# A change to a kernel

A Trainium2 kernel in Tile. Each change is traced through the code before it is run; then its result is given, and at the end why.

## The inputs

From the reference program:

~~~python
D_MODEL = 1024
BATCH = 1
SEQ = 512
DEPTH = 2
CTX_LEN = 256
GRID_W = 64
HEAD_DIM = 64
ROPE_THETA = 10000.0
QBLK = 128
EPS = 1e-6
A_HEADS = (D_MODEL // 2) // HEAD_DIM
A_KV_HEADS = A_HEADS // 4
A_WIDTH = A_HEADS * HEAD_DIM
B_WIDTH = D_MODEL - A_WIDTH
CONV_WIDTH = 31
AB_IN = A_WIDTH + 2 * A_KV_HEADS * HEAD_DIM + 2 * B_WIDTH
C_HEADS = (D_MODEL // 2) // HEAD_DIM
C_KV_HEADS = C_HEADS // 4
C_WIDTH = C_HEADS * HEAD_DIM
WINDOW = 128
D_WIDTH = D_MODEL - C_WIDTH
POOL_SIZES = (2, 4, 8, 16)
POOL_GROUP_WIDTH = D_WIDTH // len(POOL_SIZES)
CD_IN = C_WIDTH + 2 * C_KV_HEADS * HEAD_DIM + D_WIDTH
N_EXPERT_GROUPS = 4
EXPERTS_PER_GROUP = 8
N_EXPERTS = N_EXPERT_GROUPS * EXPERTS_PER_GROUP
TOP_K_INNER = 2
D_EXPERT = D_MODEL // 2
MOE_BLOCK = 128
kernel_name = 'hybrid_dit_gqa_conformer_swa_pool_hmoe'
~~~

The reference program's inputs, by name, type and shape:

~~~text
x: float32 [1, 512, 1024]
c: float32 [1, 1024]
ctx: float32 [1, 256, 1024]
c_ctx: float32 [1024]
mod_w: float32 [2, 1024, 6144]
mod_b: float32 [2, 6144]
ln1_g: float32 [2, 1024]
ln2_g: float32 [2, 1024]
w_in_ab: float32 [1, 1024, 1792]
w_out_ab: float32 [1, 1024, 1024]
q_norm_a: float32 [1, 64]
k_norm_a: float32 [1, 64]
conv_w: float32 [1, 31, 512]
conv_b: float32 [1, 512]
conv_ln_g: float32 [1, 512]
conv_ln_b: float32 [1, 512]
w_in_cd: float32 [1, 1024, 1280]
w_out_cd: float32 [1, 1024, 1024]
q_norm_c: float32 [1, 64]
k_norm_c: float32 [1, 64]
sink_c: float32 [1, 8]
pool_w: float32 [1, 4, 128, 128]
pool_scale: float32 [1, 512]
rt_grp_w: float32 [2, 1024, 4]
rt_grp_b: float32 [2, 4]
rt_exp_w: float32 [2, 1024, 32]
rt_exp_b: float32 [2, 32]
ex_gate: float32 [2, 32, 1024, 512]
ex_up: float32 [2, 32, 1024, 512]
ex_down: float32 [2, 32, 512, 1024]
~~~

## The kernel

This version passes the check below. Parts that the changes do not touch are left out, as marked.

~~~python
from contextlib import ExitStack
import concourse.bass as bass
import concourse.tile as tile
from concourse import mybir
from concourse._compat import with_exitstack
F32 = mybir.dt.float32
F32R = mybir.dt.float32r
BF = mybir.dt.bfloat16
I32 = mybir.dt.int32
AF = mybir.ActivationFunctionType
OP = mybir.AluOpType
AX = mybir.AxisListType
# ... lines 13 to 16 left out
D = 1024
KT = D // 128
NX, NC = 512, 256
XT, CT = NX // 128, NC // 128
NTK = NX + NC
TT = XT + CT
EPS = 1e-6
NE, NG, EPG, FE = 32, 4, 8, 512
# ... lines 25 to 38 left out
def const_layout():
    cols, off = {}, 0
    for name, n in (("id", 128), ("s2", 2), ("iota", 256),
# ... lines 42 to 48 left out
def hybrid_dit_kernel(ctx: ExitStack, tc: tile.TileContext, a, out, dbg=None):
# ... lines 50 to 54 left out
    keep = ctx.enter_context(tc.tile_pool(name="keep", bufs=1))
# ... lines 56 to 89 left out
    def X(t):
        return Xs[t]
    def x_tiles(*ts):
        if 0 in ts:
            xa = keep.tile([128, XT, D], F32, tag="X0", name="X0", bufs=1)
            Xs.update((t, xa[:, t, :]) for t in range(XT))
        for t in range(XT, TT):
            if t in ts:
                Xs[t] = keep.tile([128, D], F32, tag=f"X{t}", name=f"X{t}", bufs=1)
# ... lines 99 to 124 left out
    def tok(t):
        return slice(t * 128, (t + 1) * 128)
    def gemv(l, ch, w):
# ... lines 128 to 134 left out
        rows = keep.tile([128, 512], F32, tag="mrows", name="mrows", bufs=1)
        nc.vector.tensor_copy(rows, ps)
        def finish():
            pt = sm("mpt")
            for b in range(4):
                nc.tensor.matmul(pt[:, 2 * b:2 * b + 2], rows[:, b * 128:(b + 1) * 128], C("s2"), start=True, stop=True)
# ... lines 141 to 149 left out
    rowD = [{n: dram.tile([2, D], F32, name=f"row{n}{l}") for n in ("g1", "A2", "B2", "g2")} for l in range(2)]
# ... lines 151 to 166 left out
    def row_bcast(l, name, r, dst):
        nc.sync.dma_start(dst, rowD[l][name][r:r + 1, :].to_broadcast([128, D]))
# ... lines 169 to 178 left out
    def rstd_of(work, src, junk):
        return rpow(work, square_sum(work, src, junk), 1, 1.0 / D)
    class Split:
# ... lines 182 to 187 left out
        def high(self, t):
            hi = pages.new("wh", F32R)
            nc.scalar.activation(hi, t, AF.Copy)
            self.parts[0].append(hi)
        def low(self, t, eng=nc.vector):
            lo = pages.new("wl", F32R)
            eng.tensor_tensor(lo, t, self.parts[0][len(self.parts[1])].bitcast(F32), OP.subtract)
            self.parts[1].append(lo)
# ... lines 196 to 220 left out
    def qk_norm(l, t, ps, withq, v, work, room=None, fill=lambda n: None):
# ... lines 222 to 234 left out
        nc.scalar.activation(v[:, t, :], ps[:, 640:768], AF.Copy)
        ss = work.tile([128, 10], F32, tag="qss", name="qss", bufs=2)
        nc.vector.tensor_reduce(ss[:, :nh], t1[:, :nh, :], AX.X, OP.add)
# ... lines 238 to 241 left out
    def qk_rotate(l, t, n0, qn, W, mid):
# ... lines 243 to 262 left out
        if withq:
            nc.scalar.activation(qs[:, :, 0, :].bitcast(F32R), qn[:, 0:8, :], AF.Copy)
        nc.scalar.activation(ks[:, :, 0:2, :].bitcast(F32R), kn, AF.Copy)
        if withq:
            nc.vector.tensor_tensor(qs[:, :, 1, :].bitcast(F32R), qn[:, 0:8, :], qs[:, :, 0, :], OP.subtract)
        nc.vector.tensor_tensor(ks[:, :, 2:4, :].bitcast(F32R), kn, ks[:, :, 0:2, :], OP.subtract)
        return qs, ks
    def qk_trans(t, parts, QS, KS):
        qs, ks = parts
        pq = []
        if qs is not None:
            for g in range(2):
# ... lines 275 to 277 left out
                nc.scalar.activation(QS(t)[:, 4 * g:4 * g + 4, :], ps.rearrange("p (j n) -> p j n", j=4), AF.Copy)
# ... lines 279 to 282 left out
    class Attention:
        def __init__(self, l, work, units, QS, KS, v, oT, extra, between=lambda i: None):
# ... lines 285 to 287 left out
            for i in range(n + 2):
# ... lines 289 to 317 left out
                if q:
                    nc.scalar.activation(self.out(q["j"], q["t"]), q["o"][:, 0:128], AF.Copy)
# ... lines 320 to 324 left out
        def scores(self, u):
# ... lines 326 to 334 left out
            u["span"] = slice(k0, 768)
# ... lines 336 to 349 left out
        def maxi(self, u, h):
            nm = u["nm"][:, h:h + 1]
            nc.vector.tensor_reduce(nm, u["S"][h][:, u["span"]], AX.X, OP.max, negate=True)
# ... lines 353 to 369 left out
        def trans(self, u):
# ... lines 371 to 373 left out
            for c0 in range(0, 2 * nk, 4):
                ps = sm("ptp")
                n = min(4, 2 * nk - c0)
                for c in range(c0, c0 + n):
                    nc.tensor.transpose(ps[:, (c - c0) * 128:(c - c0 + 1) * 128],
                                        u["P"][c // nk][:, c % nk * 128:(c % nk + 1) * 128], ident)
                u["tp"].append((ps, c0, n))
        def evac(self, u, g):
            if g < len(u["tp"]):
                ps, c0, n = u["tp"][g]
                dst, src = u["pT"][:, c0:c0 + n, :], ps[:, :n * 128].rearrange("p (c n) -> p c n", n=128)
                nc.scalar.activation(dst, src, AF.Copy)
# ... lines 386 to 392 left out
    hD = [dram.tile([NTK, D], F32, name=f"hD{l}") for l in range(2)]
    yD = [dram.tile([NTK * 4, 512], F32, name=f"yD{l}") for l in range(2)]
    A2s = [None, None]
    class OutProj:
        def __init__(self, l, work, tiles, wo, feat, pre_a, pre_b, after_products, router, more):
            self.l, self.work, self.wo, self.feat, self.router = l, work, wo, feat, router
            nt = len(tiles)
            self.f = {}
            self.b = {}
            for r in range(1 - l, -1, -1):
                for name in ("g1", "A2", "B2")[:3 - 2 * l]:
                    b = self.b[name, r] = pages.new(name) if r else work.tile([128, D], F32, name=f"{name}b")
# ... lines 405 to 407 left out
            for i in range(nt):
# ... lines 409 to 413 left out
                if i + 2 < nt:
# ... lines 415 to 417 left out
                if i + 1 < nt:
# ... lines 419 to 433 left out
                if i + 2 < nt:
                    pre_b(tiles[i + 2])
                self.mm(s, S[s], 5, 8)
                if i == nt - 1:
# ... lines 438 to 450 left out
        def parts(self, t):
# ... lines 452 to 455 left out
            for src in self.feat(t):
                n = src.shape[1]
                nc.scalar.activation(fh[:, o:o + n, :], src, AF.Copy)
                nc.vector.tensor_tensor(fl[:, o:o + n, :], src, fh[:, o:o + n, :].bitcast(F32), OP.subtract)
# ... lines 460 to 469 left out
        def chain_a(self, t, s):
            work, r = self.work, 0 if t < XT else 1
            tmp = s["tmp"] = work.tile([128, D], F32, tag="otmp", name="otmp", bufs=1)
            for h in range(2):
                c = slice(h * 512, (h + 1) * 512)
                nc.vector.tensor_tensor(tmp[:, c], s["ps"][:, c], self.b["g1", r][:, c], OP.mult)
                nc.vector.tensor_tensor(X(t)[:, c], X(t)[:, c], tmp[:, c], OP.add)
        def chain_b(self, t, s):
            r = 0 if t < XT else 1
            hT = s["hT"] = self.work.tile([128, KT, 128], F32, tag="h2T", name="h2T", bufs=1)
            for h in range(2):
                tp = sm("h2p")
                for i in range(4):
                    k = h * 4 + i
                    nc.tensor.transpose(tp[:, i * 128:(i + 1) * 128], X(t)[:, k * 128:(k + 1) * 128], ident)
                for i in range(4):
# ... lines 486 to 489 left out
                    else:
                        nc.scalar.activation(hT[:, k, :], src, AF.Copy, scale=g)
            s["rs"] = rstd_of(self.work, X(t), s["tmp"])
# ... lines 493 to 498 left out
        def rows_a(self, t, s, eng):
            s["x2"] = self.work.tile([128, D], F32, tag="x2", name="x2", bufs=1)
            if self.l == 0:
                eng.tensor_tensor(s["x2"], X(t), self.b["A2", 0 if t < XT else 1], OP.mult)
        def rows_b(self, t, s):
# ... lines 504 to 506 left out
            else:
                nc.scalar.activation(x2, X(t), AF.Copy, scale=s["rs"][:, 0:1])
# ... lines 509 to 518 left out
    def proj(ps, h, tk, w, o, n, ks=range(KT)):
        for k in ks:
            for c, (x, p) in enumerate(((0, 0), (0, 1), (1, 0))):
                nc.tensor.matmul(ps[:, o:o + n], h(x, k, tk), w(p, k, 0, n), start=(k == 0 and c == 0),
# ... lines 523 to 550 left out
    class Conv:
# ... lines 552 to 554 left out
        def add(self, ct):
# ... lines 556 to 561 left out
            def ptap(i):
                if i == TAPS - PTAPS:
# ... lines 564 to 566 left out
                    nc.scalar.activation(self.part[ct], glu[:, ct, i:i + CW], AF.Copy, scale=w(i))
                else:
                    t = self.work.tile([128, CW], F32, tag="prod", name="prod", bufs=2)
                    nc.scalar.activation(t, glu[:, ct, i:i + CW], AF.Copy, scale=w(i))
# ... lines 571 to 591 left out
    def mixer_ab(more, after_products):
        with pool_of("m0") as m0:
            pages.add(m0, "M", 4)
            acc = m0.tile([128, 4 * CW], F32, name="acc")
            xn = [pages.new("xn") for _ in range(3)] + [acc[:, i * D:(i + 1) * D] for i in range(3)]
# ... lines 597 to 600 left out
            def ln_a(t, work, tag, bufs):
# ... lines 602 to 610 left out
                nc.vector.tensor_scalar(yn, ps, mv[:, 0:1], rs[:, 0:1], op0=OP.subtract, op1=OP.mult)
# ... lines 612 to 618 left out
            with pool_of("m0r", "right") as mr, pool_of("m0h") as mh:
                hi = mh.tile([128, KT, NTK], F32R, name="hi")
# ... lines 621 to 623 left out
                with pool_of("m0a") as work:
                    last_q, KS = mixer_ab_in(work, xn, hi, v, glu, conv)
                with pool_of("m0b") as work:
                    def last(i):
# ... lines 628 to 631 left out
                    wo = mixer_ab_att(work, lambda t: hi[:, :, tok(t)], KS, v, oT, conv, last_q, last)
# ... lines 633 to 639 left out
        for t in range(TT):
            dump(f"X0{t}", X(t))
        return slot
    def mixer_ab_in(work, xn, hi, v, glu, conv):
        la = keep.tile([128, 5, NTK], F32R, tag="X0", name="la", bufs=1)
        lows = [la[:, k, :] for k in range(5)]
        lows += [keep.tile([128, NTK], F32R, tag=f"X{t}", name=f"l{t}", bufs=1) for t in range(XT, TT)]
        def h(x, k, tk):
            return lows[k][:, tk] if x else hi[:, k, tk]
# ... lines 649 to 675 left out
        def conv_k(k):
# ... lines 677 to 683 left out
            nc.vector.tensor_copy(hi[:, k, :], hf)
            eng = nc.gpsimd if k % 2 else nc.vector
            eng.tensor_tensor(lows[k], hf, hi[:, k, :].bitcast(F32), OP.subtract)
        def mm_u(ct, b, ps, w, ks):
            col = (2 * (ct % 2) + b) * 128
            for k in ks:
                for c, (p, x) in enumerate(((0, 0), (0, 1), (1, 0))):
                    for o, n in ((0, NX), (NX, NC)):
                        nc.tensor.matmul(ps[:, o:o + n], w(p, k, col, 128), h(x, k, slice(o, o + n)),
# ... lines 693 to 761 left out
        for i in range(TT):
# ... lines 763 to 783 left out
            if i > 1:
                qk_trans(seq[i - 2], Q[i - 2], lambda t: hi[:, :, tok(t)], la)
# ... lines 786 to 792 left out
        def last(i):
            qk_trans(seq[i], Q[i], lambda t: hi[:, :, tok(t)], la)
            pages.done(rooms[i])
        return [lambda i=i: last(i) for i in (4, 5)], la
    mods = []
    def mixer_ab_att(work, QS, KS, v, oT, conv, last_q, last):
# ... lines 799 to 805 left out
        def rows():
# ... lines 807 to 811 left out
        def extra(i):
# ... lines 813 to 820 left out
            if i % 2 == 0 and n < len(jobs):
# ... lines 822 to 824 left out
                if n == 4:
                    fin.append(rows)
                if n == 6:
                    fin.append(lambda: mod_rows(0, "g2", modT[:, 0, 40:48, :]))
                if n >= len(jobs) - 2:
                    hh = n - len(jobs) + 2
                    wo[hh] = Split(raw[hh], 512)
                    st.extend((wo[hh], t) for t in raw[hh])
# ... lines 833 to 842 left out
            if len(units) - 2 <= i <= len(units):
                last(i - len(units) + 2)
# ... lines 845 to 863 left out
    class Router:
        def __init__(self, l, nt, pool):
            self.l, self.nt = l, nt
            self.LG = pool.tile([128, nt, 36], F32, name="LG")
            self.O = pool.tile([128, 2 * nt, NE], BF, name="O")
            self.sums = pool.tile([128, NE], BF, name="sums")
            self.rank = pool.tile([128, 2 * nt], F32, name="rank")
            self.m = pool.tile([128, 2, nt], F32, name="m")
# ... lines 872 to 876 left out
        def select(self, t):
            T, LG = self.temp, self.LG[:, t, :]
            gl, el = LG[:, 0:4], LG[:, 4:36].rearrange("p (g e) -> p g e", g=NG)
            gm, sc, g2, pen, em = T(1, "gm"), T(4, "sc"), T(1, "g2"), T(4, "pen"), T(NE, "em")
            nc.vector.tensor_reduce(gm, gl, AX.X, OP.max)
            nc.vector.scalar_tensor_tensor(sc, gl, gm, C("r4"), OP.is_ge, OP.mult)
            nc.vector.tensor_reduce(g2, sc, AX.X, OP.max)
            nc.vector.tensor_scalar(pen, sc, g2, NEG, op0=OP.is_lt, op1=OP.mult)
            nc.vector.tensor_tensor(em.rearrange("p (g e) -> p g e", g=NG), el, pen[:, :, None].to_broadcast([128, NG, EPG]), OP.add)
            for k in range(2):
                m, sc2, b, o = self.m[:, k, t:t + 1], T(NE, "sc2"), T(1, "b"), self.O[:, 2 * t + k, :]
                nc.vector.tensor_reduce(m, em, AX.X, OP.max)
                nc.vector.scalar_tensor_tensor(sc2, em, m, C("r32"), OP.is_equal, OP.mult)
                nc.vector.tensor_reduce(b, sc2, AX.X, OP.max)
                nc.vector.tensor_scalar(o, sc2, b, None, op0=OP.is_equal)
# ... lines 892 to 894 left out
            O2 = self.O[:, 2 * t:2 * t + 2, :]
# ... lines 896 to 899 left out
        def ranks(self, t):
            O2 = self.O[:, 2 * t:2 * t + 2, :]
# ... lines 902 to 908 left out
            rank = self.rank[:, 2 * t:2 * t + 2]
            nc.vector.tensor_reduce(rank, rk, AX.X, OP.add)
            self.eq = self.work.tile([128, 2, 256], BF, tag="r_eq", name="eq", bufs=1)
            for k in range(2):
                nc.vector.tensor_scalar(self.eq[:, k, :], C("iota"), rank[:, k:k + 1], None, op0=OP.is_equal)
# ... lines 914 to 930 left out
        def finish(self):
            val, T = self.val, self.temp
            tk, row = (T(2 * NE, n).rearrange("p (b e) -> p b e", b=2) for n in ("tk", "row"))
            nc.vector.scalar_tensor_tensor(tk, val[:, :, 1, :], 128.0, val[:, :, 0, :], OP.mult, OP.add)
            for q in range(2):
                src = tk[q * 64:(q + 1) * 64].rearrange("p b (g q i) -> p b g q i", g=2, q=2)[:, :, :, q, :]
# ... lines 937 to 945 left out
            nc.vector.scalar_tensor_tensor(sidx, tk, 4.0, row, OP.mult, OP.add)
        def weights(self, work):
            nt, gl = self.nt, self.LG[:, :, 0:4]
            T = lambda shape, name: work.tile([128] + shape, F32, name=name)
            gm, gd, gs, d, ex = T([nt], "wgm"), T([nt, 4], "wgd"), T([nt], "wgs"), T([nt], "wd"), T([nt], "wex")
            nc.vector.tensor_reduce(gm, gl, AX.X, OP.max)
            nc.vector.tensor_tensor(gd, gl, gm[:, :, None].to_broadcast([128, nt, 4]), OP.subtract)
            nc.vector.tensor_tensor(d, self.m[:, 1, :], self.m[:, 0, :], OP.subtract)
            nc.scalar.activation(gd, gd, AF.Exp)
            nc.scalar.activation(ex, d, AF.Exp)
            nc.vector.tensor_reduce(gs, gd, AX.X, OP.add)
            nc.vector.scalar_tensor_tensor(d, ex, 1.0, gs, OP.add, OP.mult)
            nc.vector.reciprocal(wt[:, :nt, 0], d)
            nc.vector.tensor_tensor(wt[:, :nt, 1], wt[:, :nt, 0], ex, OP.mult)
        def slots(self, pool, work):
            nt, val = self.nt, self.val
            self.iota = pool.tile([128, nt * 128], F32, name="iotaf")
            it = work.tile([128, nt * 128], I32, tag="ys", name="iotai", bufs=1)
            nc.gpsimd.iota(it, pattern=[[1, nt * 128]], base=0, channel_multiplier=0)
            nc.gpsimd.tensor_copy(self.iota, it)
            self.tokp = pool.tile([128, 2, NE // 2], F32, name="tokp")
            nc.vector.tensor_copy(self.tokp, gidx)
# ... lines 968 to 970 left out
            ow = work.tile([128, 2 * nt, NE], F32, tag="hi", name="ow", bufs=1)
            nc.vector.tensor_tensor(ow, self.O, wt[:, :nt, :].rearrange("p t k -> p (t k)")[:, :, None].to_broadcast([128, 2 * nt, NE]),
                                    OP.mult)
            ps = sm("wps")
            for b in range(2):
                for i in range(2 * nt):
                    eq = work.tile([128, 128], F32, name="eqf", bufs=2, tag="eqf")
                    nc.vector.tensor_scalar(eq, C("iota")[:, b * 128:(b + 1) * 128], self.rank[:, i:i + 1], None, op0=OP.is_equal)
                    nc.tensor.matmul(ps[:, b * NE:(b + 1) * NE], eq, ow[:, i, :], start=(i == 0), stop=(i == 2 * nt - 1))
            self.ws = pool.tile([128, 2, NE], F32, name="ws")
            nc.vector.tensor_copy(self.ws, ps[:, :2 * NE].rearrange("p (b e) -> p b e", b=2))
# ... lines 982 to 987 left out
    def moe(run, tail):
        l, nt = run.l, run.nt
        with pool_of(f"moe{l}") as pool:
            pages.add(pool, "S", NS[l])
            run.pools.append(pool)
            r = run.route
# ... lines 994 to 997 left out
            with pool_of(f"moew{l}") as run.wp:
# ... lines 999 to 1001 left out
    class Experts:
        def __init__(self, l, nt, pools):
            self.l, self.nt, self.ntok, self.g2b, self.pools = l, nt, nt * 128, [], pools
# ... lines 1005 to 1009 left out
        def router(self, work):
            self.route.work = work
            return self.route
# ... lines 1013 to 1016 left out
                self.W.setdefault((n, i), []).append(t)
                queue.dma_start(t, a["ex"][self.l, order[n], i, p])
                most = most and most - 1
        def used(self, *chunks):
            for c in chunks:
                pages.done(self.W.pop(c))
            self.ahead()
        def buffers(self, pool):
            self.pool = pool
            self.gu = big("gu")[:, :].rearrange("p (b n) -> p b n", b=2)
            self.yy = big("yy")[:, :].rearrange("p (b n) -> p b n", b=2)
            self.Xg = [[pool.tile([128, D], F32, name=f"Xg{b}{i}") for i in range(n)] for b, n in ((0, 3), (1, 1))]
            for t in self.Xg[0] + self.Xg[1]:
                nc.scalar.activation(t, zeros.to_broadcast([128, D]), AF.Copy)
            for ps in (self.gu, self.yy):
                nc.scalar.activation(ps.rearrange("p b n -> p (b n)"), zeros.to_broadcast([128, D]), AF.Copy)
        def gather(self, dst, idx):
            nc.gpsimd.indirect_dma_start(out=dst[:, :], out_offset=None, in_=hD[self.l][:self.ntok, :],
                                         in_offset=bass.IndirectOffsetOnAxis(ap=idx, axis=0),
                                         bounds_check=self.ntok - 1, oob_is_err=False)
        def scatter(self, b, idx):
            ys = self.wp.tile([128, 512], F32, tag=f"ys{b}", name=f"ys{b}", bufs=(3, 1)[b])
            nc.scalar.activation(ys, self.yy[:, b, :], AF.Copy)
            return lambda: self.store(ys, idx)
        def store(self, ys, idx):
            st = nc.gpsimd.indirect_dma_start(out=yD[self.l][:4 * self.ntok, :],
                                              out_offset=bass.IndirectOffsetOnAxis(ap=idx, axis=0),
                                              in_=ys[:, :], in_offset=None, bounds_check=4 * self.ntok - 1, oob_is_err=False)
            for s in self.stores:
                tc.declare_no_dep(st.ins, s, reason="rows of other assignments")
            self.stores.append(st.ins)
        def scaled(self, dst, b, w, c):
            rows = slice(c * 64, (c + 1) * 64)
            nc.vector.scalar_tensor_tensor(dst, self.yy[rows, b, :], w[rows], self.g2b[0][rows, c * 512:(c + 1) * 512], OP.mult, OP.mult)
# ... lines 1051 to 1072 stand in the diff
                    self.add(t, c, ps)
# ... lines 1074 to 1081 stand in the diff
            nc.gpsimd.tensor_tensor(lo, ys, hi.bitcast(F32), OP.subtract)
            for t in range(self.nt):
                for c in range(2):
                    rows = slice(c * 64, (c + 1) * 64)
                    ps = sm("cmb")
                    for i, y in enumerate((hi, lo)):
                        nc.tensor.matmul(ps, oh[rows, tok(t)], y[rows], start=(i == 0), stop=(i == 1))
                    self.add(t, c, ps)
        def transposed(self, src, b, n):
            xt = self.wp.tile([128, KT, 128], F32, tag=f"xt{b}", name=f"xt{b}", bufs=n)
            for h in range(2):
                ps = sm("xtp")
                for k in range(4):
                    nc.tensor.transpose(ps[:, k * 128:(k + 1) * 128], src[:, (h * 4 + k) * 128:(h * 4 + k + 1) * 128], ident)
                if self.l == 1:
                    modulate_T(1, 0, h, ps, xt)
                    continue
                dst = xt[:, h * 4:h * 4 + 4, :]
                ps = ps.rearrange("p (k n) -> p k n", k=4)
                if h:
                    nc.vector.tensor_copy(dst, ps)
                else:
                    nc.scalar.activation(dst, ps, AF.Copy)
            return xt
        def mm_gate_up(self, b, xt, q, w):
            for k in range(KT):
                for c in range(2):
                    nc.tensor.matmul(self.gu[c * 64:(c + 1) * 64, b, :], xt[:, k, q * 64:(q + 1) * 64],
# ... lines 1110 to 1116 stand in the diff
        def hidden_T(self, hh, nb):
            ps = sm("htp")
# ... lines 1119 to 1125 stand in the diff
            for f in range(4):
                for c in range(2):
                    nc.tensor.matmul(self.yy[c * 64:(c + 1) * 64, b, :], t[:, b, f % 2, f // 2, :],
                                     w[f][:, c * 512:(c + 1) * 512], start=(f == 0), stop=(f == 3))
        def main(self):
            W, Xg = self.W, self.Xg
            xT, hT = {}, {}
            NP = NE // 2
            def pair_col(t, m):
                c = (m % 2) * 8 + m // 2
                return t[:, c:c + 1]
            def gather0(m):
                self.gather(Xg[0][m % 3], pair_col(gidx[:, 0], m))
            def gather1(m):
                c = (m % 2) * 8 + m // 2
                when(cntp[0:1, c:c + 1], [POOL], lambda: self.gather(Xg[1][0], pair_col(gidx[:, 1], m)))
            def trans(m, b):
                xT[m, b] = self.transposed(Xg[b][m % 3 if b == 0 else 0], b, 2 - b)
            def down(n):
                t = hT.pop(n)
# ... lines 1146 to 1152 stand in the diff
                        self.block(1, r.ws[:, 1, e:e + 1], r.tok[:, 1, e:e + 1])
                    when(cnti[0:1, e:e + 1], COMPUTE, second)
                    self.used((n, 2))
                    return
                when(cnti[0:1, e:e + 1], [PE], lambda: self.mm_down(1, t, W[n, 2]))
                self.used((n, 2))
                self.scatter(0, sidx[:, 0, e:e + 1])()
                st = self.scatter(1, sidx[:, 1, e:e + 1])
                when(cnti[0:1, e:e + 1], [POOL], st)
            gather0(0)
            gather1(0)
            gather0(1)
            gather0(2)
            self.ahead(queue=nc.gpsimd)
            self.route.weights(self.wp)
            over = self.overflow(self.pool, self.route.cnt)
            if self.l == 1:
                self.route.slots(self.pool, self.wp)
            trans(0, 0)
            trans(0, 1)
            gather1(1)
# ... lines 1174 to 1183 stand in the diff
                hh = self.hidden(2)
                if n % 2 and m + 1 < NP:
                    trans(m + 1, 0)
                    trans(m + 1, 1)
                    if m + 3 < NP:
                        gather0(m + 3)
                    if m + 2 < NP:
# ... lines 1191 to 1204 stand in the diff
                row_bcast(self.l, "g2", len(self.g2b), t)
                self.g2b.append(t)
        def overflow(self, rp, cnt):
            nlev = (self.ntok - 2 * BLK) // BLK
            over = rp.tile([128, NE, nlev], F32, name="over")
            nc.vector.tensor_tensor(over, cnt[:, :, None].to_broadcast([128, NE, nlev]),
                                    C("lev")[:, None, :nlev].to_broadcast([128, NE, nlev]), OP.is_gt)
            self.nblk = rp.tile([128, NE], F32, name="nblk")
            nc.vector.tensor_reduce(self.nblk, over, AX.X, OP.add)
            tot = rp.tile([128, 1], F32, name="tot")
            nc.vector.tensor_reduce(tot, self.nblk, AX.X, OP.add)
            toti = rp.tile([128, 1], I32, name="toti")
            nc.vector.tensor_copy(toti, tot)
            return toti
        def rest(self, rp, toti, O, rank, nt):
            l, ns, nblk, Xr = self.l, 2 * nt, self.nblk, self.Xg[0][0]
            W = [pages.new("w") for _ in range(12)]
            nrest = nc.values_load(toti[0:1, 0:1], min_val=0, max_val=MAXOVF,
                                   skip_runtime_bounds_check_because="24 blocks of 64 hold all the assignments")
            with tc.If(nrest > 0):
                cum = [rp.tile([128, NE], F32, name=f"cum{i}") for i in range(2)]
                nc.vector.tensor_copy(cum[0], nblk)
                cur = 0
                for step in (1, 2, 4, 8, 16):
                    nc.vector.tensor_copy(cum[1 - cur][:, :step], cum[cur][:, :step])
                    nc.vector.tensor_tensor(cum[1 - cur][:, step:], cum[cur][:, step:], cum[cur][:, :NE - step], OP.add)
                    cur = 1 - cur
                inc = cum[cur]
                exc = cum[1 - cur]
                nc.vector.tensor_tensor(exc, inc, nblk, OP.subtract)
                spare = dict(tag="ys0", bufs=3) if l == 0 else dict(tag="ys", bufs=1)
                cmp = rp.tile([128, MAXOVF, NE], BF, name="cmp", **spare)
                nc.vector.tensor_tensor(cmp, inc[:, None, :].to_broadcast([128, MAXOVF, NE]),
                                        C("blk")[:, :, None].to_broadcast([128, MAXOVF, NE]), OP.is_le)
                bexp = rp.tile([128, MAXOVF], F32, name="bexp")
                nc.vector.tensor_reduce(bexp, cmp, AX.X, OP.add)
# ... lines 1241 to 1243 left out
                ob = rp.tile([128, ns, NE], F32, name="ob", **spare)
                nc.vector.tensor_tensor(ob, O, exc[:, None, :].to_broadcast([128, ns, NE]), OP.mult)
                slot = rp.tile([128, ns], F32, name="slot")
                nc.vector.tensor_reduce(slot, ob, AX.X, OP.add)
                nc.vector.scalar_tensor_tensor(slot, slot, float(BLK), rank, OP.mult, OP.add)
                low = rp.tile([128, ns], F32, name="low")
                nc.vector.tensor_scalar(low, rank, float(2 * BLK), BIG, op0=OP.is_lt, op1=OP.mult)
                sloti = rp.tile([128, ns], I32, name="sloti")
                nc.vector.scalar_tensor_tensor(sloti, slot, -float(2 * BLK), low, OP.add, OP.add)
                rows = rp.tile([128, ns], I32, name="rows")
                nc.gpsimd.iota(rows, pattern=[[512, nt], [2, 2]], base=0, channel_multiplier=4)
                fill = rp.tile([128, MAXOVF * BLK // 128], I32, name="fill")
                nc.vector.memset(fill, int(BIG))
                nc.gpsimd.dma_start(ovf[l].rearrange("(p n) o -> p (n o)", p=128), fill)
                if l == 1:
                    nc.gpsimd.dma_start(wD.rearrange("(t p k) o -> p t (k o)", p=128, k=2), wt[:, :nt, :])
                for s in range(ns):
                    nc.gpsimd.indirect_dma_start(out=ovf[l][:, :],
                                                 out_offset=bass.IndirectOffsetOnAxis(ap=sloti[:, s:s + 1], axis=0),
                                                 in_=rows[:, s:s + 1], in_offset=None,
                                                 bounds_check=MAXOVF * BLK - 1, oob_is_err=False)
                with tc.For_i(0, nrest, 1) as i:
                    e = nc.values_load(bexpi[0:1, bass.ds(i, 1)], engines=SP_ONLY, min_val=0, max_val=NE - 1,
                                       skip_runtime_bounds_check_because="clamped above")
                    for c in range(12):
                        nc.sync.dma_start(W[c], a["ex"][l, bass.ds(e, 1), c // 4, c % 4].rearrange("o p n -> (o p) n"))
                    r = rp.tile([128, 1], I32, name="r")
                    for h in range(2):
                        nc.sync.dma_start(r[h * 64:(h + 1) * 64, :], ovf[l][bass.ds(i * BLK, BLK), :])
                    rf = rp.tile([128, 3], F32, name="rf")
                    nc.vector.tensor_copy(rf[:, 0:1], r)
                    ri = rp.tile([128, 2], I32, name="ri")
                    nc.vector.tensor_tensor(ri[:, 0:1], rf[:, 0:1], C("half"), OP.add)
                    nc.vector.tensor_scalar(ri[:, 1:2], r, 2, None, op0=OP.arith_shift_right)
# ... lines 1278 to 1286 stand in the diff
                        nc.vector.tensor_scalar(ri[:, 0:1], r, 1, None, op0=OP.arith_shift_right)
                        nc.vector.memset(rf[:, 2:3], 0.0)
                        nc.gpsimd.indirect_dma_start(out=rf[:, 2:3], out_offset=None, in_=wD[:, :],
                                                     in_offset=bass.IndirectOffsetOnAxis(ap=ri[:, 0:1], axis=0),
                                                     bounds_check=2 * self.ntok - 1, oob_is_err=False)
                        self.block(0, rf[:, 2:3], rf[:, 1:2])
                    else:
                        self.rest_store(rp, ri)
            pages.done(W)
        def rest_store(self, rp, ri):
            ys = rp.tile([128, 512], F32, tag="ys1", name="ysr", bufs=1)
            nc.scalar.activation(ys, self.yy[:, 0, :], AF.Copy)
            nc.gpsimd.indirect_dma_start(out=yD[self.l][:4 * self.ntok, :],
                                         out_offset=bass.IndirectOffsetOnAxis(ap=ri[:, 0:1], axis=0),
                                         in_=ys[:, :], in_offset=None, bounds_check=4 * self.ntok - 1,
                                         oob_is_err=False)
    def combine_load(l, t):
        y = [pages.new("y") for _ in range(2)]
        src = yD[l][t * 512:(t + 1) * 512, :].rearrange("(p k q) n -> p k (q n)", k=2, q=2)
        for k in range(2):
            nc.sync.dma_start(y[k], src[:, k, :])
        return y
    def combine(t, y, g2b, eng=nc.vector):
        nc.scalar.activation(y[0], y[0], AF.Copy, scale=wt[:, t, 0:1])
        nc.vector.scalar_tensor_tensor(y[0], y[1], wt[:, t, 1:2], y[0], OP.mult, OP.add)
        eng.tensor_tensor(y[0], y[0], g2b[0 if t < XT else 1], OP.mult)
        nc.vector.tensor_tensor(X(t), X(t), y[0], OP.add)
    PAD = 8
    def mixer_cd(g2b, more, after_products):
        with pool_of("m1") as m1:
            Qs = {}
            def QS(t):
                if t not in Qs:
                    Qs[t] = pages.new("QS1", F32R, (128, 8, 128), [keep, m1])
# ... lines 1321 to 1324 left out
            with pool_of("m1k") as mk:
                KS = mk.tile([128, 4, NTK], F32R, name="KS1")
                us = mk.tile([128, 4, NX + 2 * PAD], F32, name="us")
                with pool_of("m1a") as work:
                    pages.add(work, "E", 9)
                    last = mixer_cd_in(m1, mk, g2b, QS, KS, v, us)
                    pages.drop(work)
                with pool_of("m1b") as work:
                    wo = mixer_cd_att(work, QS, KS, v, us, oT, uT, last)
# ... lines 1334 to 1341 left out
    def mixer_cd_in(m1, mk, g2b, QS, KS, v, us):
# ... lines 1343 to 1349 left out
        def rows(t, eng=nc.vector, then=lambda: None):
            y = Y[t]
            combine(t, y, g2b, eng)
            then()
            ss = square_sum(mk, X(t), y[1])
            def normed():
                rs = rpow(mk, ss, 1, 1.0 / D)
                nc.vector.tensor_scalar(y[0], X(t), rs[:, 0:1], None, op0=OP.mult)
                if t >= XT:
                    pages.free.append((keep, f"X{t}"))
# ... lines 1360 to 1362 left out
        def trans(t):
# ... lines 1364 to 1372 left out
            hi = pages.new("hi", F32R, (128, KT, 128))
            pages.done(y[0:1])
            lo = pages.new("lo", F32R, (128, KT, 128))
            for g in range(2):
# ... lines 1377 to 1383 left out
                ks = slice(4 * g, 4 * g + 4)
                nc.vector.tensor_copy(hi[:, ks, :], hf[:, ks, :])
                nc.vector.tensor_tensor(lo[:, ks, :], hf[:, ks, :], hi[:, ks, :].bitcast(F32), OP.subtract)
            pages.done(y[1:2])
            Y[t] = hi, lo
        def u_trans(t):
# ... lines 1390 to 1392 left out
            nc.scalar.activation(us[:, :, PAD + t * 128:PAD + (t + 1) * 128], ps.rearrange("p (g n) -> p g n", g=4), AF.Copy)
# ... lines 1394 to 1396 left out
        def h(t):
            return lambda x, k, tk: Y[t][x][:, k, :]
# ... lines 1399 to 1417 left out
        rows(seq[0], then=lambda: highs(wq, slice(0, 2)))()
        highs(wq, slice(2, 4))
        lows(wq)
        trans(seq[0])
        rows(seq[1])()
        for i, t in enumerate(seq):
            P[t] = big("qps")
            qkv(t, i)
            if i == 0:
                highs(wu, slice(0, 4))
# ... lines 1428 to 1440 left out
            def fill(n):
                if i + 2 < TT:
                    nxt.append(rows(seq[i + 2], nc.vector))
# ... lines 1444 to 1450 left out
            if t < XT:
                U[t] = mk.tile([128, 512], F32, tag="ut", name="ut", bufs=2)
                nc.scalar.activation(U[t], pu, AF.Copy)
# ... lines 1454 to 1458 left out
        def last():
            qk_trans(seq[-1], Q[seq[-1]], QS, KS)
            u_trans(seq[-1])
        return rotate, last
    def pool_sum(work, g, us, w):
# ... lines 1464 to 1473 left out
        def centre():
            q = work.tile([128, NX], F32, tag="q", name="q", bufs=2)
            nc.vector.scalar_tensor_tensor(q[:, 16:NX - 16], r[:, 16:NX - 16], 1.0 / w, u[:, 16:NX - 16], OP.mult, OP.subtract)
            for o, i0 in ((0, 0), (NX - 16, 16)):
                nc.vector.tensor_tensor(q[:, o:o + 16], r[:, o:o + 16], ic[:, i0:i0 + 16], OP.mult)
                nc.vector.tensor_tensor(q[:, o:o + 16], q[:, o:o + 16], u[:, o:o + 16], OP.subtract)
            return q
        return centre
    def mixer_cd_att(work, QS, KS, v, us, oT, uT, last):
# ... lines 1483 to 1489 left out
        def rows():
# ... lines 1491 to 1493 left out
        def extra(i):
# ... lines 1495 to 1497 left out
            if i == 1:
                last[0]()
            if i == 2:
                last[1]()
# ... lines 1502 to 1505 left out
            if 0 <= n < len(jobs):
# ... lines 1507 to 1511 left out
                if n == 6:
                    fin.append(rows)
                if n == 7:
                    fin.append(lambda: mod_rows(1, "g2", modT[:, 1, 40:48, :]))
                if n >= len(jobs) - 2:
                    hh = n - len(jobs) + 2
                    wo[hh] = Split(raw[hh], 512)
                    st.extend((wo[hh], t) for t in raw[hh])
# ... lines 1520 to 1523 left out
        def pool(g):
            mean = pool_sum(work, g, us, POOLS[g])
            def mix(q):
# ... lines 1527 to 1530 left out
                nc.scalar.activation(uT[g // 2][:, g % 2, :], py, AF.Copy, scale=plsc[:, g:g + 1])
# ... lines 1532 to 1541 left out
        units = [(j, t) for t in range(XT) for j in range(4)]
        Attention(1, work, units, QS, KS, v, oT, extra, between)
        for f in low:
            f()
        for w, t in st:
            w.step(t)
        return wo
    right = [ExitStack(), ExitStack()]
    def extra_slot(l):
        gp = right[0].enter_context(pool_of(f"route{l}", "right"))
        p = right[1].enter_context(pool_of(f"x4{l}", "right"))
        pages.add(p, "T", NT[l])
        nt = TT if l == 0 else XT
        run = Experts(l, nt, [keep, p])
        run.route = Router(l, nt, gp)
        run.ahead(spare=(5, 2)[l])
        runs.append(run)
        return run
    runs, first = [], []
    def next_weights():
        first.append(load(a["w_in_cd"][0], 2, [keep], nc.scalar))
    def before_experts():
        runs[1].gates()
        runs[1].ahead(FIRST[0])
    def close_slot():
        for t in list(pages.held.values()):
            if t[1][0] is runs[-1].pools[1]:
                pages.done([t[0]])
        pages.drop(runs[-1].pools[1])
        right[1].close()
        right[0].close()
    run = mixer_ab(lambda: extra_slot(0), lambda: runs[0].ahead(FIRST[0]))
    moe(run, next_weights)
# ... lines 1575 to 1582 stand in the diff
    f = np.float32
    c = np.zeros((128, NCONST), f)
    def put(name, v):
        o, n = CONST[name]
        c[:, o:o + n] = np.asarray(v, f).reshape(-1, n)
    p = np.arange(128)
    put("id", np.eye(128))
    put("iota", np.concatenate([p % 64, 64 + p % 64])[None])
    put("s2", np.stack([p % 32 == 0, p % 32 == 1], 1))
    row = np.repeat(np.arange(NX // 64, dtype=f), 64)
    col = np.tile(np.arange(64, dtype=f), NX // 64)
    inv = f(10000.0) ** (-np.arange(16, dtype=f) / f(16))
    ang = np.concatenate([row[:, None] * inv, col[:, None] * inv], -1).astype(f)
    for name, fn in (("cos", np.cos), ("sin", np.sin)):
        put(name, fn(ang).astype(f).reshape(XT, 128, 32).transpose(1, 0, 2).reshape(128, -1))
    put("r4", np.arange(4, 0, -1)[None])
    put("r32", np.arange(32, 0, -1)[None])
    put("p", p[:, None])
    put("half32k", 32768 + (p >= 64)[:, None])
    put("half", (p >= 64)[:, None])
    put("blk", np.arange(MAXOVF)[None])
    put("lev", 2 * BLK + BLK * np.arange(10)[None])
    ic = []
    t = np.arange(NX)
    for w in POOLS:
        lo = np.clip(t - w // 2, 0, NX)
        hi = np.clip(t - w // 2 + w, 0, NX)
        v = (f(1.0) / (hi - lo).astype(f))
        ic += [v[:16], v[-16:]]
    put("icnt", np.concatenate(ic)[None])
    return c
def layouts(i):
    import numpy as np
    i = {k: np.asarray(v) for k, v in i.items()}
    def rows(w, n=D):
# ... lines 1618 to 1633 left out
    mw = rows(i["mod_w"])
# ... lines 1635 to 1639 left out
    ug = np.stack([u.reshape(D, 4, 128), g.reshape(D, 4, 128)], 2).reshape(D, 2, 512)
    w4 = np.zeros((4, 4, 128, PAGE), wa.dtype)
    w4[0:3] = paged(rows(np.stack([ug[:, 0], ug[:, 1], q])))
    w4[3, :2] = paged(rows(kv))
# ... lines 1644 to 1646 left out
    w3[0, :2] = paged(rows(wc[:, 512:768]))
    w3[1] = paged(rows(pairs(wc[:, :512])))
    w3[2] = paged(rows(wc[:, 768:]))
    o["w_in_cd"] = w3
    wo = np.stack([i["w_out_ab"][0], i["w_out_cd"][0]])
    att = wo[:, :512].reshape(2, 2, 4, 64, D).transpose(0, 2, 1, 3, 4).reshape(2, 512, D)
    wo = rows(np.concatenate([att, wo[:, 512:]], 1))
# ... lines 1654 to 1661 left out
    rt = rows(np.concatenate([i["rt_grp_w"], i["rt_exp_w"]], 2))
    o["rt_w"] = rt.transpose(1, 0, 2, 3).reshape(128, -1)
    gt = rows(i["ex_gate"]).reshape(2, NE, 128, KT, 2, 256)
    up = rows(i["ex_up"]).reshape(2, NE, 128, KT, 2, 256)
# ... lines 1666 to 1670 left out
    ex[:, :, 2] = paged(rows(i["ex_down"]))
    o["ex"] = ex
    return {k: np.ascontiguousarray(v) for k, v in o.items()}
def kernel(**inputs):
# ... lines 1675 to 1684 left out
    out = nc.dram_tensor("out_0_dram", (NX, D), _mybir.dt.float32, kind="ExternalOutput").ap()
# ... lines 1686 to 1688 left out
    return r.results[0]["out_0_dram"].reshape(1, NX, D)
~~~

## The check

Each version is built for the chip and then run in the instruction-level simulator with its race detector on. The run must end, and the outputs must be finite and agree with the reference within bounds. A version can fail by a data race, a semaphore race, a deadlock, NaN or inf, wrong values, a read of memory that it has not written, or a refusal by the build. The simulator fills memory that was never written with NaN and refuses most reads of bytes that still belong to an earlier tile. Tile gives a tile its slot at its first write; tiles of one tag take their slots in the order in which the code first writes them, while other ready work may be reordered; a deadlock over slots is found when the kernel is built.

## Change 1, to the kernel above

~~~diff
--- before.py
+++ after.py
@@ -1051,22 +1051,29 @@
         def add(self, t, c, ps):
             x = X(t)[:, c * 512:(c + 1) * 512]
             nc.vector.tensor_tensor(x, x, ps, OP.add)
-        def result(self, n, eng):
+        def result(self, n):
             q, e = n % 2, order[n]
             if q == 0:
                 self.hi, self.lo = (self.wp.tile([128, D], F32R, tag=nm, name=nm, bufs=1) for nm in ("hi", "lo"))
             ys = self.wp.tile([128, D], F32, tag="ys", name="ys", bufs=1)
             rows = slice(q * 64, (q + 1) * 64)
+            halves = [slice(c * 512, (c + 1) * 512) for c in range(2)]
             for c in range(2):
-                self.scaled(ys[rows, c * 512:(c + 1) * 512], 0, self.route.ws[:, 0, e:e + 1], c)
-            nc.scalar.activation(self.hi[rows], ys[rows], AF.Copy)
-            eng.tensor_tensor(self.lo[rows], ys[rows], self.hi[rows].bitcast(F32), OP.subtract)
-        def combine(self, m):
-            c0 = (m % 2) * 8 + m // 2
+                self.scaled(ys[rows, halves[c]], 0, self.route.ws[:, 0, e:e + 1], c)
+            last = n == NE - 1
+            for c in halves if last else [slice(0, D)]:
+                nc.scalar.activation(self.hi[rows, c], ys[rows, c], AF.Copy)
+                (nc.vector if last else nc.gpsimd).tensor_tensor(self.lo[rows, c], ys[rows, c], self.hi[rows, c].bitcast(F32), OP.subtract)
+        def onehot(self, tk):
             oh = self.wp.tile([128, self.ntok], F32R, tag="oh", name="oh", bufs=1)
-            nc.vector.tensor_scalar(oh, self.route.iota, self.route.tokp[:, 0, c0:c0 + 1], None, op0=OP.is_equal)
-            for t in range(self.nt):
-                for c in range(2):
+            nc.vector.tensor_scalar(oh, self.route.iota, tk, None, op0=OP.is_equal)
+            return oh
+        def pair_onehot(self, m):
+            c = (m % 2) * 8 + m // 2
+            return self.onehot(self.route.tokp[:, 0, c:c + 1])
+        def combine(self, oh):
+            for c in range(2):
+                for t in range(self.nt):
                     ps = sm("cmb")
                     for i, y in enumerate((self.hi, self.lo)):
                         nc.tensor.matmul(ps, oh[:, tok(t)], y[:, c * 512:(c + 1) * 512], start=(i == 0), stop=(i == 1))
@@ -1074,8 +1081,7 @@
         def block(self, b, w, tk):
             hi, lo = (self.wp.tile([128, 512], F32R, tag=nm, name=nm, bufs=1) for nm in ("bhi", "blo"))
             ys = self.wp.tile([128, D], F32, tag="ys", name="ys", bufs=1)[:, 0:512]
-            oh = self.wp.tile([128, self.ntok], F32R, tag="oh", name="oh", bufs=1)
-            nc.vector.tensor_scalar(oh, self.route.iota, tk, None, op0=OP.is_equal)
+            oh = self.onehot(tk)
             for c in range(2):
                 self.scaled(ys[c * 64:(c + 1) * 64], b, w, c)
             nc.scalar.activation(hi, ys, AF.Copy)
@@ -1110,7 +1116,7 @@
                                      w[k][:, c * 512:(c + 1) * 512], start=(k == 0), stop=(k == KT - 1))
         def hidden(self, nb, tag="hh"):
             sg = self.wp.tile([128, 2, 256], F32, tag="sg", name="sg", bufs=1)
-            hh = self.wp.tile([128, nb, 256], F32, tag=tag, name="hh", bufs=1)
+            hh = self.wp.tile([128, 2, 256], F32, tag=tag, name="hh", bufs=1)
             nc.scalar.activation(sg[:, :nb], self.gu[:, :nb, 0:256], AF.Silu)
             nc.vector.tensor_tensor(hh[:, :nb], sg[:, :nb], self.gu[:, :nb, 256:512], OP.mult)
             return hh
@@ -1119,7 +1125,7 @@
             for b in range(nb):
                 for c in range(2):
                     nc.tensor.transpose(ps[:, (2 * b + c) * 128:(2 * b + c + 1) * 128], hh[:, b, c * 128:(c + 1) * 128], ident)
-            t = self.wp.tile([128, 2, 2, 2, 64], F32, tag="ht", name="ht", bufs=1)
+            t = self.wp.tile([128, 2, 2, 2, 64], F32, tag="ht", name="ht", bufs=1 + self.l)
             nc.vector.tensor_copy(t[:, :nb].rearrange("p b c g n -> p (b c g n)"), ps[:, :nb * 256])
             return t
         def mm_down(self, b, t, w):
@@ -1146,7 +1152,7 @@
                 e = order[n]
                 self.mm_down(0, t, W[n, 2])
                 if self.l == 1:
-                    self.result(n, nc.gpsimd if n < NE - 1 else nc.vector)
+                    self.result(n)
                     r = self.route
                     def second():
                         self.mm_down(1, t, W[n, 2])
@@ -1174,10 +1180,12 @@
             for n in range(NE):
                 m, e = n // 2, order[n]
                 w = W[n, 0] + W[n, 1]
+                if n == NE - 1 and self.l == 1:
+                    self.rest(self.wp, over, self.route.O, self.route.rank, self.nt)
                 self.mm_gate_up(0, xT[m, 0], n % 2, w)
                 when(cnti[0:1, e:e + 1], [PE], lambda: self.mm_gate_up(1, xT[m, 1], n % 2, w))
                 if self.l == 1 and n % 2 and m > 0:
-                    self.combine(m - 1)
+                    self.combine(self.pair_onehot(m - 1))
                 self.used((n, 0), (n, 1))
                 if self.l == 0 and n >= NE - 2:
                     self.gates()
@@ -1191,14 +1199,18 @@
                         gather1(m + 2)
                 if n:
                     down(n - 1)
-                if n == NE - 1:
+                if n == NE - 1 and self.l == 0:
                     self.rest(self.wp, over, self.route.O, self.route.rank, self.nt)
                 hT[n] = self.hidden_T(hh, 2)
-            down(NE - 1)
             if self.l == 0:
+                down(NE - 1)
                 self.gates()
             else:
-                self.combine(NP - 1)
+                down(NE - 1)
+                self.combine(self.pair_onehot(NP - 1))
+                for c in range(2):
+                    for t in range(self.nt):
+                        nc.scalar.dma_start(out[t * 128:(t + 1) * 128, c * 512:(c + 1) * 512], X(t)[:, c * 512:(c + 1) * 512])
         def gates(self):
             while len(self.g2b) < 1 + (self.nt > XT) and any(p[0] is keep for p in pages.free):
                 t = pages.new("g2b", pools=[keep])
@@ -1278,9 +1290,9 @@
                     nc.gpsimd.indirect_dma_start(out=Xr[:, :], out_offset=None, in_=hD[l][:self.ntok, :],
                                                  in_offset=bass.IndirectOffsetOnAxis(ap=ri[:, 1:2], axis=0),
                                                  bounds_check=self.ntok - 1, oob_is_err=False)
-                    xt = self.transposed(Xr, 1, 1)
+                    xt = self.transposed(Xr, 0, 2)
                     self.mm_gate_up(0, xt, 0, W[0:8])
-                    t = self.hidden_T(self.hidden(1, "hhr"), 1)
+                    t = self.hidden_T(self.hidden(1, ("hhr", "hh")[l]), 1)
                     self.mm_down(0, t, W[8:12])
                     if l == 1:
                         nc.vector.tensor_copy(rf[:, 1:2], ri[:, 1:2])
@@ -1575,8 +1587,6 @@
     close_slot()
     run = mixer_cd(run.g2b, lambda: extra_slot(1), before_experts)
     moe(run, lambda: None)
-    for t in range(XT):
-        nc.scalar.dma_start(out[t * 128:(t + 1) * 128, :], X(t))
     close_slot()
 def constants():
     import numpy as np
~~~

### Trace

1. Hunks in order.
 - `result` loses `eng` and splits the n = 31 work into halves (tags `hi`, `lo`, `ys`).
 - `onehot`/`pair_onehot` carry the `oh` write. `combine(oh)` swaps its loops (`cmb` PSUM, `X`).
 - `block` calls `onehot`.
 - `hidden` always shapes `hh` as [128,2,256].
 - `ht` gets `bufs=1 + self.l`.
 - For l = 1, `rest` moves to the head of n = 31.
 - The output DMAs move into `main`, by column halves.
 - `rest` takes `xt0` (2 slots) in place of `xt1`, and for l = 1 tag `hh` in place of `hhr`.
 - The old output loop is gone.

2. `result`. At n = 30, q = 0, rows 0:64, `last` is False: one slice 0:1024, ACT writes `hi`, GpSimd writes `lo`. At n = 31, q = 1, rows 64:128, slices 0:512 and 512:1024, with Vector doing the subtract. `for c in halves if last else [slice(0, D)]` parses as one conditional iterable. Both SBUF inputs, `ys[rows, c]` and `self.hi[rows, c]`, start at partition 64, one quadrant, so the Vector engine page's hang rule (two SBUF inputs starting in different quadrants) has no instance. The output is F32R, as before. All of `hi` is covered by 0:64 from n = 30 and 64:128 from n = 31.

3. `combine`. Is the right pair in `self.hi`? At n = 31, `combine(self.pair_onehot(14))` runs before `down(30)`, which makes the new tiles at q = 0; `self.hi` still names pair 14, filled by `down(28)` at n = 29 and `down(29)` at n = 30. `pair_onehot(14)`: c = 0*8+7 = 7, the old c0. At the end `pair_onehot(15)`: c = 8+7 = 15, same formula. Each `cmb` group is two matmuls, start then stop, then an add. Swapping t and c touches disjoint X regions. Correct.

4. `onehot(tk)` in `block`: `tk` is `r.tok[:, 1, e:e+1]` or `rf[:, 1:2]`, the operands used before. The `oh` allocation order in `block` is now still after `bhi`, `blo`; `ys` is only written later. No cycle: each earlier `oh` has had its last matmul traced.

5. The moved `rest`, live values at the head of n = 31 with l = 1: `hT[30]`, `xT[15,0]`, `xT[15,1]`, `hi`/`lo` of pair 14, W[30,2], W[31,0..2]. Each tag is taken in turn.
 - `ht`: `hT[30]` was written at the end of n = 30. With one slot, `rest`'s `t` would wait on `down(30)`, which comes after, a deadlock. The slot count is 1 + 1 = 2. `hT[29]` was last read by `down(29)` in n = 30, so its slot is free. `hT[31]` is written after `down(30)`, so a slot is there too.
 - `xt0`: `trans(15, 0)` ran at n = 29 (m+1 = 15). Its neighbour `xT[14,0]` was last read at n = 29 by `mm_gate_up(0, xT[14, 0], 1, w)`. Two slots, one held: `rest` gets the other. Under the old `xt1` with one slot it would have waited on `xT[15,1]`; the diff changed that to `self.transposed(Xr, 0, 2)`.
 - `hh`, `sg`: n = 30's `sg` was consumed inside `hidden(2)` and its `hh` by `hidden_T(hh, 2)`, both in n = 30; n = 31's are made after `rest`.
 - `ys`: `result(29)` and its readers are over; `cmp`, `ob` and the block's `ys` follow one another as before.
 - `bhi`, `blo`, `oh`: `second` for n = 29 is past; pair 13's `oh` was read at n = 29.

6. Is `Xr = self.Xg[0][0]` still needed? Pair 15 uses index 15 % 3 = 0, the same buffer. It was gathered at m = 12 (n = 25), and `trans(15, 0)` read it at n = 29. `rest` overwrites it only after that transpose, and the tile framework tracks that WAR. `xT[15,0]` holds the data. Closed by the n = 29 `trans(m + 1, 0)`.

7. PSUM. `rest` writes `gu[:, 0]` with `mm_gate_up(0, xt, 0, ...)`; n = 30's `gu` was read by `hidden(2)` in n = 30. Afterwards n = 31's `mm_gate_up(0, xT[15,0], 1, w)` restarts with `start=(k == 0 ...)`. The PSUM page says a first matmul clears the bits of its bank and the quadrants it writes; c = 0 and c = 1 outputs are in different quadrants. For `yy[:, 0]`: `rest`'s block reads it, then `down(30)` writes with `start=(f == 0)`. In `hidden`, nb = 1 writes `hh[:, :1]` and `hidden_T(…, 1)` reads b = 0 only, so the unwritten half is not read; the same holds for `t[:, :nb]`, read at b = 0.

8. Data for `rest` at this earlier point: `over`, `O`, `rank`, `nblk`, `wt` were made before the loop; `hD[1]`, `g2b[0]` were already used by earlier experts. `exc` and `slot` come from those alone. The index stores in `ovf` and `wD` keep their own tracked order.

9. Weight pages. `W = [pages.new("w") for _ in range(12)]` formerly ran with W[31,2] held (4 pages): 16 in all. Now held are W[30,2], W[31,0], W[31,1], W[31,2], 16 pages, plus 12 = 28 if all were already loaded. If W[31,2] was not yet loaded, `used` calls `ahead` after `pages.done(W)`, which is harmless. Would 28 exist? `NS[1]`, `NT[1]`, the page count of `keep` and the body of `pages.new` are left out. A 4 KiB page makes 28 pages 112 KiB; l = 1's visible other tiles (`Xg` 16, X 16, `xt0`/`xt1` 12, `hi`/`lo` 8, `ys` 4, `bhi`/`blo` 4, `ht` 4, others) come to roughly 80 to 90 KiB, so against the SBUF page's 208 KiB it is possible but close. The printed lines show no shortage.

10. Space. l = 1: `ht` +2 KiB, `hhr` −1 KiB. l = 0: `hhr` 1 to 2 KiB, +1 KiB. The total cannot be formed from the printed lines.

11. l = 0: `rest` stays after `down(30)`. There `ht` has one slot; `hT[30]` is read by `down(30)`, and `hT[31]` comes after `rest`. The `hh` of n = 31 is live across `rest`, but tag `hhr` is kept for l = 0. `xt0`: `xT[15,0]` was already read by `mm_gate_up`. No wait closes on itself.

12. Output. The last writes of X are `second` within `down(31)`, and then `combine(pair 15)`. The DMAs follow in the code, reading `X(t)` halves that `add` wrote, so RAW is tracked. t = 0..3 and c = 0..1 cover 512 × 1024 once. `rest` has already added its share; only addition order differs. The removed loop wrote the same bytes, and nothing printed after `moe` changes X.

13. Weighing. No race, stale read or wrong index was found. The riskiest new access is `rest`'s `ht` tile beside the live `hT[30]`, closed by `bufs=1 + self.l`; next is its `xt` beside `xT[15,0]`, closed by the two `xt0` slots. The open risk is 28 pages against unseen counts, which would be a build refusal. The forecast is a pass.

Verdict before the run: it passes the check (chance of passing: 70 in 100).

### Result

The version passed the check.

## Why change 1 passed

A near version deadlocked:

~~~text
DeadlockException: Deadlock detected!
Tile xt1_17041 (needed by I-16942, BassTileConditionalBlock from kernel.py::1236) is waiting for a slot of tag 'xt1' (without tag= or offset=, a tile's tag is its name) of pool 'moew1' (bufs=1); all of that tag's slots are held by xt1_16702.
If the tiles on a line above must be live at the same time, raise bufs= for their tag or give some of them another tag.
  line 1696, in kernel: with _tile.TileContext(nc) as tc:
~~~

From that version to this one:

~~~diff
--- before.py
+++ after.py
@@ -1291,5 +1291,5 @@
                                                  in_offset=bass.IndirectOffsetOnAxis(ap=ri[:, 1:2], axis=0),
                                                  bounds_check=self.ntok - 1, oob_is_err=False)
-                    xt = self.transposed(Xr, 1, 1)
+                    xt = self.transposed(Xr, 0, 2)
                     self.mm_gate_up(0, xt, 0, W[0:8])
                     t = self.hidden_T(self.hidden(1, ("hhr", "hh")[l]), 1)
~~~

For `l == 1` the change moves `self.rest(...)` to the head of `n == NE - 1`, ahead of `self.mm_gate_up(0, xT[m, 0], n % 2, w)` and the conditional `self.mm_gate_up(1, xT[m, 1], n % 2, w)`. At that point `xT[15, 0]` and `xT[15, 1]`, made by `trans` at n = 29, both still await a read.

`transposed` allocates `tag=f"xt{b}"` with `bufs=n`, and `trans` passes `2 - b`. So `xt1` has one slot, held by `xT[15, 1]`, while `xt0` has two, of which only `xT[15, 0]` holds one: `xT[14, 0]` had its last read at n = 29.

The near version called `self.transposed(Xr, 1, 1)`. Its message says that `xt1_17041` waits for a slot of tag `xt1` in `moew1` (bufs=1), held by `xt1_16702`. That holder is `xT[15, 1]`, the last `xt1` tile that the code makes before `rest`; its last reader stands after `rest`. `self.transposed(Xr, 0, 2)` takes the free `xt0` slot. The old position of `rest`, after both `mm_gate_up` calls, had protected the `xt1` request.

The same count applies to `ht`: `hT[30]` stays live until `down(30)`, and `bufs=1 + self.l` gives `rest` a second slot. The rule, that a new tile must find a slot whose holder's remaining readers are not themselves held up behind it, comes from the message and the code.

On a chip. No chip run of this version is shown, and a pass in the simulator leaves that open.

The trace in hindsight. The forecast was right. Step 5 decided it: it counted two `xt0` slots with one held, and named the `xt1` wait on `xT[15,1]` that the near version's message then showed. Its `ht` count, 1 + 1 = 2 beside `hT[30]`, also stands. Steps 9 and 10 rested on left-out lines: `NS`, `NT`, `pages.new` and the full space total. The 80 to 90 KiB in step 9 was an estimate; the tiles it names sum to 64 KiB. The pass settles the doubt over page counts and space for the build, though not how many pages were free.

To carry over. When a block that allocates tiles is moved ahead of the readers of live tiles, count for each tag it uses the slots against the tiles whose last reader now comes after it.
